# A change to a kernel

A Trainium2 kernel in raw Bass for eight cores. Each change is traced through the code before it is run; then its result is given, and at the end why.

## The inputs

From the reference program:

~~~python
D_MODEL = 1024
BATCH = 1
SEQ = 1024
DEPTH = 1
HY_WIDTH = 768
HY_ORDER = 2
HY_SHORT_CONV = 3
HY_EMB_DIM = 33
HY_FILTER_HIDDEN = 64
HY_FAST_DECAY = 0.3
HY_SLOW_DECAY = 1.5
HY_DECAY_TARGET = 1e-2
HY_MOD_SHIFT = 0.0
HEAD_DIM = 64
HEADS_PER_GROUP = 8
DILATED_GROUPS = ((128, 1), (512, 4), (2048, 16))
N_GROUPS = 3
AT_HEADS = N_GROUPS * HEADS_PER_GROUP
AT_QKV = AT_HEADS * HEAD_DIM
AT_WIDTH = HEADS_PER_GROUP * HEAD_DIM
BAND_BLOCK = 64
NORM_EPS = 1e-6
NEG_INF = -1e30
IN_COLS = 3 * HY_WIDTH + HY_WIDTH + 3 * AT_QKV + AT_WIDTH + 2 * D_MODEL
kernel_name = 'hybrid_hyena_dilated_attn_encoder_block'
_drawn_inputs = setup_inputs
def setup_inputs(seed: int = 0) -> dict:
    key = jax.random.key(seed)
    ks = jax.random.split(key, 20)
    f32 = jnp.float32
    def nrm(k, shape, scale):
        return jax.random.normal(k, shape, f32) * scale
    return {
        'x': nrm(ks[0], (BATCH, SEQ, D_MODEL), 1.0),
        'norm_g': 1.0 + nrm(ks[1], (DEPTH, D_MODEL), 0.05),
        'w_in': nrm(ks[2], (DEPTH, D_MODEL, IN_COLS), D_MODEL ** -0.5),
        'b_in': nrm(ks[3], (DEPTH, IN_COLS), 0.02),
        'conv_w': nrm(ks[4], (DEPTH, HY_SHORT_CONV, 3 * HY_WIDTH), HY_SHORT_CONV ** -0.5),
        'conv_b': nrm(ks[5], (DEPTH, 3 * HY_WIDTH), 0.02),
        'hf_w1': nrm(ks[6], (DEPTH, HY_EMB_DIM, HY_FILTER_HIDDEN), HY_EMB_DIM ** -0.5),
        'hf_b1': nrm(ks[7], (DEPTH, HY_FILTER_HIDDEN), 0.02),
        'hf_w2': nrm(ks[8], (DEPTH, HY_FILTER_HIDDEN, HY_FILTER_HIDDEN), HY_FILTER_HIDDEN ** -0.5),
        'hf_b2': nrm(ks[9], (DEPTH, HY_FILTER_HIDDEN), 0.02),
        'hf_w3': nrm(ks[10], (DEPTH, HY_FILTER_HIDDEN, HY_FILTER_HIDDEN), HY_FILTER_HIDDEN ** -0.5),
        'hf_b3': nrm(ks[11], (DEPTH, HY_FILTER_HIDDEN), 0.02),
        'hf_w4': nrm(ks[12], (DEPTH, HY_FILTER_HIDDEN, HY_ORDER * 2 * HY_WIDTH), 0.02),
        'hf_freq': 1.0 + nrm(ks[13], (DEPTH, HY_FILTER_HIDDEN), 0.05),
        'hy_skip': nrm(ks[14], (DEPTH, HY_ORDER, HY_WIDTH), 0.1),
        'q_norm_g': 1.0 + nrm(ks[15], (DEPTH, HEAD_DIM), 0.05),
        'k_norm_g': 1.0 + nrm(ks[16], (DEPTH, HEAD_DIM), 0.05),
        'w_hy_out': nrm(ks[17], (DEPTH, HY_WIDTH, D_MODEL), HY_WIDTH ** -0.5),
        'w_at_out': nrm(ks[18], (DEPTH, AT_WIDTH, D_MODEL), AT_WIDTH ** -0.5),
        'w_out': nrm(ks[19], (DEPTH, D_MODEL, D_MODEL), D_MODEL ** -0.5),
    }
def setup_inputs(seed=0):
    import zlib
    import numpy as np
    out = dict(_drawn_inputs(seed))
    spreads = {}
    factors = {'hf_b1': 4.566,
     'hf_b2': 4.061,
     'hf_b3': 3.887,
     'q_norm_g': 8.0,
     'k_norm_g': 8.0,
     'hf_freq': 2.681}
    for name, (base, spread) in spreads.items():
        noise = np.random.default_rng([zlib.crc32(name.encode()), seed]).standard_normal(out[name].shape)
        drawn = base * np.exp(spread * noise) if base else spread * noise
        out[name] = jnp.asarray(drawn.astype(out[name].dtype))
    for name, factor in factors.items():
        out[name] = (out[name] * factor).astype(out[name].dtype)
    return out
~~~

## The kernel

This version passes the check below. Parts that the changes do not touch are left out, as marked.

~~~python
from contextlib import ExitStack
import concourse.bass as bass
from concourse import mybir
F32 = mybir.dt.float32
F32R = mybir.dt.float32r
ACT = mybir.ActivationFunctionType
ALU = mybir.AluOpType
CORES = 8
P = 128
D = 1024
S = 1024
KT = D // P
HY = 768
HYT = HY // P
HD = 64
# ... lines 16 to 18 left out
PAIRS = 4
# ... lines 20 to 24 left out
NB_IN = 80
EPS = 1e-6
OWN_STEP = 4
# ... lines 28 to 31 left out
LEFT, RIGHT, OWN, CLASS = 0, 128, 256, 256
# ... lines 33 to 37 left out
NJ, NM = 8, 16
CH = 128
CHUNKS = HY // CH
class Arena:
    def __init__(self, nc, start, end):
        self.nc, self.at, self.end = nc, start, end
    def take(self, name, shape, dt=F32):
        n = 4
        for d in shape[1:]:
            n *= d
        t = self.nc.alloc_sbuf_tensor_at(name, shape, dt, offset=self.at)
        self.at += (n + 31) // 32 * 32
        assert self.at <= self.end, (name, self.at, self.end)
        return t
def sems(ctx, nc, *names):
    return [ctx.enter_context(nc.semaphore(n)) for n in names]
class Panels:
    ELEMS = 2048
    def __init__(self, ctx, nc, name, arena, sources, raw, more=None):
        self.sources = sources
        self.raw = [arena.take(f"{name}_raw{b}", [P, self.ELEMS]) for b in range(raw)]
        if more:
# ... lines 60 to 74 stand in the diff
            eng.wait_ge(self.low_done, u - self.n_raw + 1)
        src = self.sources[u]
        eng.dma_start(self.raw[b][:].rearrange("p (k n) -> p k n", k=src.shape[1]), src).then_inc(self.loaded[b], 16)
    def high(self, act, u, free=None):
# ... lines 79 to 91 stand in the diff
    def __init__(self, ctx, nc, io, at_raw, at_split):
        self.sources = [columns(io[name], 0, D, k, k + 2) for name, k1 in (("w_at_out", PAIRS), ("w_hy_out", HYT), ("w_out", KT)) for k in range(0, k1, 2)]
        size = 4 * Panels.ELEMS
        self.raw = [Arena(nc, at, at + size).take(f"wout_raw{b}", [P, Panels.ELEMS]) for b, at in enumerate(at_raw)]
        self.split = [Arena(nc, at, at + 2 * size).take(f"wout_split{b}", [P, 2, Panels.ELEMS], F32R) for b, at in enumerate(at_split)]
        self.loaded = sems(ctx, nc, "wout_loaded0", "wout_loaded1")
        self.high_done, self.low_done, self.used = sems(ctx, nc, "wout_high", "wout_low", "wout_used")
    def load(self, eng, u):
        if u >= 2:
            eng.wait_ge(self.low_done, u - 1)
        eng.dma_start(self.raw[u % 2][:].rearrange("p (k n) -> p k n", k=2), self.sources[u]).then_inc(self.loaded[u % 2], 16)
    def high(self, act, u):
        act.wait_ge(self.loaded[u % 2], 16 * (u // 2 + 1))
        if self.SLOT[u] in self.SLOT[:u]:
            act.wait_ge(self.used, u - self.SLOT[:u][::-1].index(self.SLOT[u]))
        act.activation(self.split[self.SLOT[u]][:, 0, :], self.raw[u % 2][:], ACT.Copy).then_inc(self.high_done, 1)
    def low(self, dve, u):
        dve.wait_ge(self.high_done, u + 1)
        split = self.split[self.SLOT[u]]
        dve.tensor_tensor(split[:, 1, :], self.raw[u % 2][:], split[:, 0, :].bitcast(F32), ALU.subtract).then_inc(self.low_done, 1)
    def part(self, u, which):
        return self.split[self.SLOT[u]][:, which, :].rearrange("p (k n) -> p k n", k=2)
def columns(w, first, width, k0=0, k1=None):
    return w.rearrange("(k p) n -> p k n", p=P)[:, k0:k1, first:first + width]
def token_sources(a, b):
    return [(a, t * P) if t * P < NAT_A else (b, t * P - NAT_A) for t in range(KT)]
def normalise(nc, ps, keep, arena, over, io):
    xa, xb = keep["xa"], keep["xb"]
    sq, cols_in, cols_p, eps, panels = keep["sq"], keep["cols_in"], keep["cols_p"], keep["eps"], keep["panels"]
# ... lines 121 to 126 left out
    with ExitStack() as ctx:
        x_in = sems(ctx, nc, *[f"x_in{t}" for t in range(KT)])
        gain_in, table_in, scale_in, rows_clear, rows_ready, cols_full, cols_kept, gains_ready = sems(
            ctx, nc, "gain_in", "table_in", "scale_in", "rows_clear", "rows_ready", "cols_full", "cols_kept", "gains_ready")
        eps_ready, squared, root_done, rstd_done, scaled, turned, x_high, x_low = sems(
            ctx, nc, "eps_ready", "squared", "root_done", "rstd_done", "x_scaled", "x_turned", "x_high", "x_low")
        bank = lambda t: ps[:, 2 * (t % 3):2 * (t % 3) + 2, :].rearrange("p a (k n) -> p (a k) n", n=P)
        with nc.Block() as block:
            @block.sync
            def _(sync):
                sync.dma_start(xt[:, 0, :], io["x_nat"][0:P, :]).then_inc(x_in[0], 16)
                sync.dma_start(gain[:], io["norm_g"][0].partition_broadcast(P)).then_inc(gain_in, 16)
# ... lines 139 to 143 left out
            def _(pool):
                pool.memset(eps[:], EPS).then_inc(eps_ready, 1)
                pool.dma_start(sq[:], io["squares"]).then_inc(table_in, 16)
                pool.memset(rows_in[:], 0.0).then_inc(rows_clear, 1)
                pool.memset(rows_p[:], 0.0).then_inc(rows_clear, 1)
                pool.dma_start(keep["q_gain"][:], io["q_scale"]).then_inc(scale_in, 16)
                pool.wait_ge(rows_clear, 2)
                pool.dma_start(rows_in[0:NB_IN, :], io["b_in"].rearrange("a (c p) -> (a c) p", p=P)).then_inc(rows_ready, 16)
# ... lines 152 to 159 left out
            def _(act):
                def square(t):
                    act.wait_ge(x_in[t], 16)
                    if t:
                        act.wait_ge(squared, t)
                    act.activation(ps[:, 6:8, :].rearrange("p a n -> p (a n)"), xt[:, t, :], ACT.Square,
                                   accum_out=stat[:, 0, t:t + 1]).then_inc(squared, 1)
                def root(t):
                    act.wait_ge(squared, t + 1)
                    act.activation(stat[:, 1, t:t + 1], stat[:, 0, t:t + 1], ACT.Sqrt, bias=eps[:], scale=1.0 / D).then_inc(root_done, 1)
                def high(t):
                    dst, col = tiles[t]
                    act.wait_ge(turned, t + 1)
                    act.activation(dst[0][:, :, col:col + P], bank(t), ACT.Copy).then_inc(x_high, 1)
# ... lines 174 to 186 left out
            def _(dve):
# ... lines 188 to 190 left out
                def scale(t):
                    dve.wait_ge(rstd_done, t + 1)
                    dve.scalar_tensor_tensor(xt[:, t, :], xt[:, t, :], stat[:, 2, t:t + 1], gain[:], ALU.mult, ALU.mult).then_inc(scaled, 1)
                def low(t):
                    dst, col = tiles[t]
# ... lines 196 to 214 left out
                dve.tensor_scalar(keep["q_gain"][:], keep["q_gain"][:], cols_p[:, ROW_QG:ROW_QG + 1], None, ALU.mult).then_inc(gains_ready, 1)
            @block.tensor
            def _(pe):
                ident = sq[:, 0, :]
                pe.wait_ge(table_in, 16)
                for t in range(KT):
# ... lines 221 to 225 left out
                    last.then_inc(turned, 1)
# ... lines 227 to 229 left out
                pe.transpose(ps[:, 6, P:2 * P], rows_p[:], ident).then_inc(cols_full, 1)
# ... lines 231 to 236 left out
def hyena_in(nc, ps, keep, arena, later, io, v_tok, x1_tok):
    xa, xb, xe, panels = keep["xa"], keep["xb"], keep["xe"], keep["panels"]
    ident, cols_in, cols_p, h_t, x2g = keep["sq"][:, 0, :], keep["cols_in"], keep["cols_p"], keep["h_t"], keep["x2g"]
# ... lines 240 to 249 left out
    eps = keep["eps"]
    FULL = 2 * HYT
    SIDES = 3 * HYT
    with ExitStack() as ctx:
        tok_out = sems(ctx, nc, "tok_out0", "tok_out1")
        proj_done, bank_free, z_clear, z_ready, conv_step, conv_done, turned, tok_ready = sems(
            ctx, nc, "proj_done", "bank_free", "z_clear", "z_ready", "conv_step", "conv_done", "turned", "tok_ready")
        xe_in0, xe_in1, gain_in, xe_by_act, xe_by_dve, xe_turned = sems(
            ctx, nc, "xe_in0", "xe_in1", "gain_ext_in", "xe_by_act", "xe_by_dve", "xe_turned")
        xe_in = (xe_in0, xe_in1)
        mask_in, mlp_clear, mlp_in, mlp_prod, mlp_step, mlp_done = sems(
            ctx, nc, "mask_in", "mlp_clear", "mlp_in", "mlp_prod", "mlp_step", "mlp_done")
        with nc.Block() as block:
            @block.sync
            def _(sync):
# ... lines 265 to 269 left out
                for h in range(2):
                    sync.dma_start(gain[h][:], io["norm_g"][0][512 * h:512 * h + 512].partition_broadcast(P)).then_inc(gain_in, 16)
# ... lines 272 to 277 left out
            def _(pool):
# ... lines 279 to 283 left out
                for e in range(2):
                    pool.dma_start(h_t[64 * e:64 * e + 33, :], io["z_t"][:, e * S:(e + 1) * S]).then_inc(mlp_in, 16)
                    for n, name in enumerate(("hf_w1", "hf_w2", "hf_w3")):
                        w = io[name]
                        pool.dma_start(hw[64 * e:64 * e + w.shape[0], n, 64 * e:64 * e + HD], w).then_inc(mlp_in, 16)
                for n in range(FULL):
                    pool.wait_ge(tok_ready, n + 1)
                    dst = (v_tok, x1_tok)[n // HYT]
                    i = n % HYT
                    pool.dma_start(dst[i], tok[:, n % 2].rearrange("p j c -> p (j c)")).then_inc(tok_out[n % 2], 16)
# ... lines 294 to 296 left out
            def _(pe):
# ... lines 298 to 318 left out
                def turn(n):
# ... lines 320 to 322 left out
                    if n in MLP_AT:
                        pe.wait_ge(mlp_step, 7 * MLP_AT.index(n) + 1)
                    if n in EXT_AT:
                        pe.wait_ge(xe_by_dve, 4 * EXT_AT.index(n) + 4)
                    rows = zc[:, n % 2, :].rearrange("p (s j) -> p j s", j=NJ)
                    for j in range(NJ):
                        last = pe.transpose(ps[:, 4 + 2 * (n % 2) + j // 4, (j % 4) * P:(j % 4 + 1) * P], rows[:, j], ident)
                    last.then_inc(turned, 1)
# ... lines 331 to 356 left out
            def _(act):
                def evacuate(n):
                    act.wait_ge(proj_done, n + 1)
                    bias = cols_in[:, n:n + 1]
# ... lines 361 to 366 left out
                    act.activation(z[:, n % 2, 1:w + 1], src[:, 0:w], ACT.Identity, bias=bias).then_inc(z_ready, 1)
                    act.wait_ge(z_ready, n + 1)
                    act.sem_inc(bank_free, 1)
                def keep_tokens(n):
                    act.wait_ge(turned, n + 1)
                    if n >= 2:
                        act.wait_ge(tok_out[n % 2], 16 * (n // 2))
                    act.activation(tok[:, n % 2].rearrange("p j n -> p (j n)"),
                                   ps[:, 4 + 2 * (n % 2):6 + 2 * (n % 2), :].rearrange("p a n -> p (a n)"), ACT.Copy).then_inc(tok_ready, 1)
                def square_tile(i):
# ... lines 377 to 384 left out
                    act.activation(stat[:, 1, i:i + 1], stat[:, 0, i:i + 1], ACT.Sqrt, bias=eps[:], scale=1.0 / D).then_inc(xe_by_act, 1)
                def high_tile(i):
                    at = EXT_AT[i]
                    act.wait_ge(xe_turned, i + 1)
                    act.activation(xe[0][:, :, i * P:(i + 1) * P], ps[:, 4 + 2 * (at % 2):6 + 2 * (at % 2), :].rearrange("p a (k n) -> p (a k) n", n=P),
                                   ACT.Copy).then_inc(xe_by_act, 1)
# ... lines 391 to 406 left out
            def _(dve):
                def taps(n, out, sources, count):
                    tap = [cols_p[:, n + 18 * j:n + 18 * j + 1] for j in range(3)]
                    shift = cols_p[:, ROW_CONV_B + n:ROW_CONV_B + n + 1]
                    dve.tensor_scalar(out, sources[0], tap[0], shift, ALU.mult, ALU.add).then_inc(conv_step, 1)
                    dve.wait_ge(conv_step, count + 1)
                    dve.scalar_tensor_tensor(out, sources[1], tap[1], out, ALU.mult, ALU.add).then_inc(conv_step, 1)
                    dve.wait_ge(conv_step, count + 2)
                    dve.scalar_tensor_tensor(out, sources[2], tap[2], out, ALU.mult, ALU.add).then_inc(conv_done, 1)
                def convolve(n):
                    dve.wait_ge(z_ready, n + 1)
                    if n < FULL:
                        if n >= 2:
                            dve.wait_ge(turned, n - 1)
                        taps(n, zc[:, n % 2, :], [z[:, n % 2, j:j + S] for j in range(3)], 2 * n)
                    else:
# ... lines 423 to 425 left out
                        before = z[:, n % 2, 1 + LEFT:1 + LEFT + 1]
                        dve.tensor_tensor(before, before, mask[:], ALU.mult).then_inc(conv_step, 1)
# ... lines 428 to 445 left out
                def scale_tile(i):
# ... lines 447 to 450 left out
                    for h in range(2):
                        x = xt[:, i % 2, 512 * h:512 * h + 512]
                        dve.scalar_tensor_tensor(x, x, stat[:, 2, i:i + 1], gain[h][:], ALU.mult, ALU.mult).then_inc(xe_by_dve, 1)
                def low_tile(i):
                    at = EXT_AT[i]
                    dve.wait_ge(xe_by_act, 3 * i + 3)
                    dve.tensor_tensor(xe[1][:, :, i * P:(i + 1) * P], ps[:, 4 + 2 * (at % 2):6 + 2 * (at % 2), :].rearrange("p a (k n) -> p (a k) n", n=P),
                                      xe[0][:, :, i * P:(i + 1) * P].bitcast(F32), ALU.subtract).then_inc(xe_by_dve, 1)
                for n in range(SIDES):
                    if n % 2 == 0:
                        panels.low(dve, n // 2 + 1)
                    convolve(n)
                    if n + 1 in EXT_AT:
                        scale_tile(EXT_AT.index(n + 1))
                    if n in MLP_AT:
                        mlp_layer(MLP_AT.index(n))
                    if n in EXT_AT:
                        low_tile(EXT_AT.index(n))
def first_column(kind, g):
    return COL_QKV + ("q", "k", "v").index(kind) * 1536 + g * 512
VALUE_TILES = [(0, "a", P * t, P) for t in range(4)] + [(0, "a", 512, 64), (1, "e", CLASS, P), (1, "e", CLASS + P, 64),
# ... lines 472 to 483 stand in the diff
    return (COL_GATE_AT + 512 * n if kind == "gate" else first_column(kind, n)), 512
def in_panels(w):
    out = [columns(w, first, 256) for first in range(0, 3 * HY, 256)]
    for job, part in PANELS:
        first, width = job_columns(*ROW_JOBS[job])
        out.append(columns(w, first, width) if width == 256 else columns(w, first, width, 4 * part, 4 * part + 4))
    return out
def own_inputs(nc, ps, keep, arena, later, io, mix):
# ... lines 492 to 501 stand in the diff
        first_row.append(len(rows))
        if kind in "kv":
            rows += [(job, where, col, width, t) for t, (g, where, col, width) in enumerate(VALUE_TILES) if g == n]
        else:
            rows.append((job, "e", OWN, P, None))
    first_row.append(len(rows))
    kind_of = lambda i: ROW_JOBS[rows[i][0]][0]
# ... lines 509 to 532 stand in the diff
        for _, r in due:
            step("turn", r)
    with ExitStack() as ctx:
        bias_in, half_used, row_full, row_kept, sq_ready, sum_ready, root_ready, recip, normed, turned, k_kept, turn_kept, hy_done, gate_done = sems(
# ... lines 537 to 546 stand in the diff
                return row_full, first_row[job + 1]
            return half_used, sum(part == 0 and ROW_JOBS[job][0] != "hy" for job, part in PANELS[:before + 1])
        with nc.Block() as block:
            @block.sync
            def _(sync):
                for u in range(U0 + panels.n_raw, UNTIL):
                    panels.load(sync, u)
                mix.load_early(sync, panels)
            @block.gpsimd
# ... lines 556 to 564 stand in the diff
                    job, part = PANELS[u - U0]
                    tiles, width = (KT, 256) if kind_of(i) == "hy" else (4, 512)
                    ends = kind_of(i) == "hy" or part == 1
                    if i == first_row[job]:
                        pe.wait_ge(panels.low_done, u + 1)
                    if part == 0 and i >= BANKS:
                        pe.wait_ge(row_kept, i - BANKS + 1)
                    _, where, col, n, _ = rows[i]
                    x = xa if where == "a" else xe
                    for k in range(tiles):
                        for wp, xp in SPLIT:
                            last = pe.matmul(ps[0:n, i % BANKS, 0:width], x[xp][:, 4 * part + k, col:col + n], panels.part(u, wp)[:, k, :],
                                             start=(part == 0 and k == 0 and wp == xp), stop=(ends and k == tiles - 1 and wp == 1))
                    if ends:
                        last.then_inc(row_full, 1)
                    elif i + 1 == first_row[job + 1]:
                        last.then_inc(half_used, 1)
                def turn(r):
                    n = rows[turned_rows[r]][3]
                    i = turned_rows[r]
                    if kind_of(i) == "hy":
                        pe.wait_ge(hy_done, ROW_JOBS[rows[i][0]][1] + 1)
                    else:
                        pe.wait_ge(normed, norm_rows.index(i) + 1)
                    if r >= 2:
                        if kind_of(turned_rows[r - 2]) == "k":
                            pe.wait_ge(k_kept, keys_until(r - 1))
# ... lines 592 to 598 stand in the diff
            @block.scalar
# ... lines 600 to 606 stand in the diff
                        act.wait_ge(row_kept, i + 1)
                        act.activation(g, g, ACT.Silu if n == 0 else ACT.Sigmoid).then_inc(gate_done, 1)
                    elif kind == "hy":
# ... lines 610 to 636 stand in the diff
                        dve.wait_ge(bias_in, 16 * (job + 1))
# ... lines 638 to 657 stand in the diff
                    dve.tensor_tensor(by_head, by_head, norm[0:w, r % RING, 2, :].unsqueeze(2).to_broadcast([w, HEADS, HD]), ALU.mult).then_inc(normed, 1)
                def turn(r):
# ... lines 660 to 672 stand in the diff
    return slice(4 * (j % 2) + j // 2, P, NJ)
class MixInputs:
    def __init__(self, ctx, nc, low, early, io, v_tok, x1_tok):
        self.io, self.v_tok, self.x1_tok = io, v_tok, x1_tok
        at_start = low.at
        self.filt = low.take("filter_mid", [P, NM, 2, CH])
        self.stage_f = low.take("stage_filter", [P, NJ, 2, 2, CH])
        self.spectra = low.take("spectra", [P, 3, 4, 2, 2 * CH])
        at_scores = low.at - 8 * N_KEYS
        at_spectra = low.at - 4 * 3 * 4 * 2 * 2 * CH
        at_folded = low.at
        self.folded = low.take("filter_folded", [P, 4, 2, 2, CH])
        self.dec = low.take("decay_chunk", [P, 4, 4, CH])
        at_tapped = low.at
        self.tapped = low.take("filter_taps", [P, 2, 2, 2, 2, CH])
        at_w4 = low.at
        self.w4 = low.take("w4_all", [P, 2, HY])
# ... lines 690 to 708 left out
        slot = 8 * Panels.ELEMS
# ... lines 710 to 717 left out
        self.dft_in, self.w4_in, self.zero_in, self.v_in, self.x1_in, self.dist_in = sems(ctx, nc, "dft_in", "w4_in", "zero_in", "v_in", "x1_in", "dist_in")
        self.dec_in = sems(ctx, nc, *[f"dec_in{n}" for n in range(4)])
# ... lines 720 to 725 left out
    def load_early(self, eng, panels):
        last = len(panels.sources)
        eng.wait_ge(panels.low_done, last - 2)
        eng.dma_start(self.w4z[0:HD], self.io["w4_zero"]).then_inc(self.zero_in, 16)
        eng.dma_start(self.w4z[HD:HD + 1], self.io["hy_skip"].rearrange("a o c -> a (o c)")).then_inc(self.zero_in, 16)
# ... lines 731 to 733 left out
        for d in range(2):
            eng.dma_start(self.w4[64 * d:64 * d + HD], self.io["hf_w4"].rearrange("k (o d c) -> k d o c", o=2, d=2)[:, d]).then_inc(self.w4_in, 16)
# ... lines 736 to 915 left out
def step_counts():
    order, nth, seen = {}, {}, {}
    def count(*step):
# ... lines 919 to 925 left out
WHOLE = [t for t in range(NV) if VALUE_TILES[t][3] == P]
SHORT = [t for t in range(NV) if VALUE_TILES[t][3] < P]
def attend_and_mix(ctx_all, nc, ps, keep, high, mix, io, out_rows, stored):
    k_t, q_t, val, at_gate, ident, stat = keep["k_t"], keep["q_t"], keep["val"], keep["at_gate"], keep["sq"][:, 0, :], keep["stat"]
# ... lines 930 to 946 left out
    panels = OutPanels(ctx_all, nc, io, (mix.at_raw, at_stage), mix.at_split + [at_mid_t, mix.at_late])
# ... lines 948 to 956 left out
    slots = lambda n: slice(2 * (n % 2), 2 * (n % 2) + 2)
# ... lines 958 to 963 left out
    with ExitStack() as ctx:
        zero_full, zero_ready, taps_full, row_cleared, taps_ready, folded_ready, f_full, f_kept, k_full, k_kept = sems(
# ... lines 966 to 998 left out
        with nc.Block() as block:
            @block.sync
            def _(sync):
# ... lines 1002 to 1005 left out
                def gate():
# ... lines 1007 to 1054 left out
                do = dict(gate=gate, taps=taps, second=second, first=first, inverse=inverse, filter=filter, spectrum=spectrum, load=load, store=store)
# ... lines 1056 to 1058 left out
            def _(pool):
# ... lines 1060 to 1074 left out
                do = dict(taps=taps, first=first, inverse=inverse, filter=filter)
                all_steps(lambda name, *a: do[name](*a) if name in do else None)
            @block.tensor
            def _(pe):
                def score(e):
                    rows, pair = slice(64 * (e % 2), 64 * (e % 2) + 64), e // 2
# ... lines 1081 to 1088 left out
                def turn(e):
# ... lines 1090 to 1092 left out
                    for at, t in enumerate(WHOLE + SHORT):
                        n = VALUE_TILES[t][3]
                        bank, slot = (4 + at // 4, at % 4) if n == P else (6, at - len(WHOLE))
# ... lines 1096 to 1250 left out
                def own(c):
# ... lines 1252 to 1275 left out
                def up(u, *half_of):
                    job = (panels.AT, panels.HY, panels.OUT)[int(u >= panels.HY[0]) + int(u >= panels.OUT[0])]
# ... lines 1278 to 1310 left out
                do = dict(up=up, turn_merged=turn_merged, score=score, turn=turn, weigh=weigh, out=out, zero=zero_taps, taps=taps, filter=filter, spectrum=spectrum, first=first,
# ... lines 1312 to 1314 left out
            def _(act):
# ... lines 1316 to 1319 left out
                def turn(e):
# ... lines 1321 to 1346 left out
                def first(c, o, n):
# ... lines 1348 to 1352 left out
                    act.activation(stages[o][:, 4 * n:4 * n + 4].rearrange("p j h c -> p h j c"),
                                   ps[:, first_bank(c, o, n):first_bank(c, o, n) + 2, :].rearrange("p h (j c) -> p h j c", j=4), ACT.Copy).then_inc(d_kept, 1)
                def inverse(c, s):
# ... lines 1356 to 1360 left out
                    act.activation(mid_t[:, 8 * s:8 * s + 8].rearrange("p (m h) c -> p h m c", h=2),
                                   ps[:, 6:8, :].rearrange("p h (m c) -> p h m c", m=4), ACT.Copy).then_inc(i_kept, 1)
                def own(c):
# ... lines 1364 to 1366 left out
                    act.activation(own_rows[:].rearrange("p (h a) n -> p h (a n)", h=2), ps[:, 6:8, 0:2 * CH], ACT.Copy).then_inc(own_kept, 1)
                def own_last(c):
                    act.wait_ge(y_ready, c + 1)
                    act.activation(y_high[:, c, :], y_own[:], ACT.Copy).then_inc(y_high_done, 1)
                def high(u):
# ... lines 1372 to 1383 left out
                def turn_merged(h):
                    act.wait_ge(m_turned, h + 1)
                    act.activation(m_high[:, 4 * h:4 * h + 4, :].rearrange("p k n -> p (k n)"), ps[:, 6 + h, :], ACT.Copy).then_inc(m_high_done, 1)
                do = dict(high=high, turn_merged=turn_merged, score=score, turn=turn, out=out, filter=filter, spectrum=spectrum, first=first, inverse=inverse, own=own, own_last=own_last)
                all_steps(lambda name, *a: do[name](*a) if name in do else None)
            @block.vector
            def _(dve):
                def score(e):
# ... lines 1392 to 1399 left out
                    dve.tensor_scalar(stat[:, 1, e:e + 1], stat[:, 0, e:e + 1], -HEAD_SLOPE ** (e + 1), None, ALU.mult).then_inc(neg_ready, 1)
                def turn(e):
# ... lines 1402 to 1405 left out
                def gate():
# ... lines 1407 to 1410 left out
                    dve.tensor_tensor(og[:].rearrange("p (e d) -> p e d", d=HD), ps[:, 7, :].rearrange("p (e d) -> p e d", d=HD),
                                      stat[:, 3, :].unsqueeze(2).to_broadcast([P, HEADS, HD]), ALU.mult).then_inc(o_ready, 1)
                    dve.wait_ge(o_ready, 1)
                    dve.tensor_tensor(og[:], og[:], at_gate[:], ALU.mult).then_inc(o_ready, 1)
# ... lines 1415 to 1418 left out
                def zero_taps(o):
# ... lines 1420 to 1422 left out
                    for i in range(ZERO_PARTS):
                        cols = slice(2 * CH * i, 2 * CH * (i + 1))
                        dve.tensor_tensor(zero[32 * i:32 * i + 1, o], ps[0:1, 0:2, :].rearrange("p a n -> p (a n)")[:, cols],
                                          w4z[HD:HD + 1, HY * o + 2 * CH * i:HY * o + 2 * CH * (i + 1)], ALU.add).then_inc(zero_ready, 1)
# ... lines 1427 to 1444 left out
                def second(c, o, g):
# ... lines 1446 to 1448 left out
                    if g == 0:
                        dve.wait_ge(k_kept, 8 * c + 8)
# ... lines 1451 to 1453 left out
                    dve.tensor_tensor(prod.rearrange("p (x k) n -> p x k n", x=2),
                                      ps[:, 4 + g % 2, :].rearrange("p (x n) -> p x n", x=2).unsqueeze(2).to_broadcast([P, 2, 2, 2 * CH]),
                                      spec.unsqueeze(1).to_broadcast([P, 2, 2, 2 * CH]), ALU.mult).then_inc(prod_done, 1)
                    dve.wait_ge(prod_done, at)
                    if o == 0:
                        dve.wait_ge(own_full, latest(("second", c, o, g), "own"))
# ... lines 1460 to 1462 left out
                    dve.tensor_tensor(ybuf[:, g, 1], prod[:, 1], prod[:, 2], ALU.add).then_inc(y_done, 1)
# ... lines 1464 to 1466 left out
                def last_product(c, n):
# ... lines 1468 to 1474 left out
                    dve.tensor_tensor(pairs(u), ps[:, bank:bank + 2, 0:2 * CH].rearrange("p b (a c) -> p b a c", a=2), pairs(x1),
                                      ALU.mult).then_inc(r_used, 1)
                def own_last(c):
# ... lines 1478 to 1480 left out
                    dve.tensor_tensor(y_own[:], ps[:, 5, 0:P], x2g[:, c, :], ALU.mult).then_inc(y_ready, 1)
# ... lines 1482 to 1485 left out
                def gate_at():
                    dve.wait_ge(panels.used, len(panels.AT))
                    dve.wait_ge(x_full, nth["second", CHUNKS - 1, 0, 3])
                    dve.tensor_tensor(merged[:], ps[:, 0:2, :].rearrange("p a n -> p (a n)"), gates[:, D:2 * D], ALU.mult).then_inc(at_gated, 1)
                def merge(h):
# ... lines 1491 to 1495 left out
                    dve.tensor_tensor(branch[:, cols], ps[:, 2 + h, :], gates[:, cols], ALU.mult).then_inc(branch_ready, 1)
                    dve.wait_ge(branch_ready, h + 1)
                    dve.tensor_tensor(merged[:, cols], merged[:, cols], branch[:, cols], ALU.add).then_inc(merged_ready, 1)
# ... lines 1499 to 1506 left out
                def store():
                    for h in range(2):
                        cols = slice(512 * h, 512 * h + 512)
                        dve.wait_ge(sum_full, h + 1)
                        dve.tensor_tensor(x_own[:, cols], ps[:, h, :], x_own[:, cols], ALU.add).then_inc(o_added, 1)
                do = dict(low=low, gate_at=gate_at, merge=merge, turn_merged=turn_merged, store=store, score=score, turn=turn, gate=gate, out=out, zero=zero_taps, taps=taps, second=second, last=last_product, own_last=own_last)
                all_steps(lambda name, *a: do[name](*a) if name in do else None)
def program(nc, io, out):
    v_tok = nc.dram_tensor("v_tok_d", (CHUNKS, P, NJ * CH), F32).ap()
    x1_tok = nc.dram_tensor("x1_tok_d", (CHUNKS, P, NJ * CH), F32).ap()
    end = nc.sbuf_usable_end
    end_in = (end - 4 * Panels.ELEMS) // 64 * 64
    with ExitStack() as ctx:
        [stored] = sems(ctx, nc, "stored")
        ps = ctx.enter_context(nc.psum_tensor("psum", [P, 8, 512], F32))
        base = (nc.sbuf_base + 63) // 64 * 64
        kept = Arena(nc, base, end)
        keep = {"sq": kept.take("squares_sb", [P, 2, P]), "cols_in": kept.take("cols_in", [P, NB_IN]),
                "cols_p": kept.take("cols_p", [P, ROWS_P]), "eps": kept.take("eps_sb", [P, 1]),
                "q_gain": kept.take("q_gain", [P, PAIRS]), "stat": kept.take("softmax_stat", [P, 4, HEADS]),
                "x2g": kept.take("x2_gated", [P, HYT, P]), "h_t": kept.take("h_t", [P, S])}
        written_later = kept.at
        keep |= {"o_parts": [kept.take(f"o_{n}", [P, PAIRS, P], F32R) for n in ("high", "low")],
                "y_parts": [kept.take(f"y_{n}", [P, HYT, P], F32R) for n in ("high", "low")]}
        main = Arena(nc, kept.at, end)
        start = main.at
        keep["xa"] = [main.take(f"xa_{n}", [P, KT, NAT_A], F32R) for n in ("high", "low")]
        at_ext = main.at
        keep["xe"] = [main.take(f"xe_{n}", [P, KT, EXT], F32R) for n in ("high", "low")]
        keep["panels"] = Panels(ctx, nc, "win", main, in_panels(io["w_in"]), 2, Arena(nc, end_in, end))
        after = main.at
        keep["xb"] = [main.take(f"xb_{n}", [P, KT, NAT_B], F32R) for n in ("high", "low")]
        normalise(nc, ps, keep, Arena(nc, main.at, end_in), Arena(nc, at_ext, after), io)
        hyena_in(nc, ps, keep, Arena(nc, main.at, end_in), Arena(nc, written_later, start), io, v_tok, x1_tok)
        own = Arena(nc, after, end_in)
        keep["mix"] = own.take("mixing_gates", [P, 2 * D])
# ... lines 1543 to 1551 stand in the diff
        attend_and_mix(ctx, nc, ps, keep, Arena(nc, after_gates, end), mix, io, out, stored)
def transform_tables():
    import math
    import numpy as np
    f32 = np.float32
    bq = np.arange(8)
    tau = 2.0 * np.pi
    a = np.arange(16)
    def times(j):
        return (64 * a[None, :] + 8 * bq[:, None] + j).reshape(-1)
    def inverse(k1, c, n):
        angle = tau * k1 * n / 2048.0
        sign = np.where((n // 64) % 2, -1.0, 1.0)
        return np.where(k1 > 0, np.where(c == 0, 2 * np.cos(angle), -2 * np.sin(angle)), np.where(c == 0, 1.0, sign)) / 2048.0
    col_b, col_c, col_m = (x.reshape(-1) for x in np.meshgrid(bq, np.arange(2), np.arange(8), indexing="ij"))
    m1 = np.zeros((8, 2, 128, 128))
    i2 = np.zeros((8, 2, 128, 128))
    for j in range(8):
# ... lines 1570 to 1598 left out
    rows = (8 * (2 * bb + c) + 4 * (jj % 2) + jj // 2).argsort()
# ... lines 1600 to 1636 left out
    pair = np.kron(np.eye(2), np.ones((64, 64)))
# ... lines 1638 to 1650 left out
def kernel(**inputs):
# ... lines 1652 to 1666 left out
    for core in range(CORES):
        back, r = divmod(core, OWN_STEP)
        x = given["x"][0][::-1] if back else given["x"][0]
        own = OWN_STEP * np.arange(S // OWN_STEP) + r
        rows = np.concatenate([np.maximum(own[:128] - 1, 0), own[:128] + 1, own])
# ... lines 1672 to 1679 left out
    io = {k[3:]: nc.dram_tensor(k, a.shape, _mybir.dt.from_np(a.dtype), kind="ExternalInput").ap() for k, a in maps[0].items()}
# ... lines 1681 to 1684 left out
    for core in range(CORES):
        back, r = divmod(core, OWN_STEP)
        own = OWN_STEP * np.arange(P) + r
        y[0, S - 1 - own if back else own] = results[core]["out_rows"]
    return y
~~~

## The check

Each version is built for the chip and then run in the instruction-level simulator with its race detector on. The run must end, and the outputs must be finite and agree with the reference within bounds. A version can fail by a data race, a semaphore race, a deadlock, NaN or inf, wrong values, a read of memory that it has not written, or a refusal by the build. The simulator fills memory that was never written with NaN and refuses most reads of bytes that still belong to an earlier tile.

## Change 1, to the kernel above

~~~diff
--- before.py
+++ after.py
@@ -60,15 +60,13 @@
             self.raw.append(more.take(f"{name}_raw{raw}", [P, self.ELEMS]))
         self.n_raw = len(self.raw)
         self.split = [arena.take(f"{name}_split{b}", [P, 2, self.ELEMS], F32R) for b in range(2)]
-        self.name, self.wide_from = name, len(sources)
+        self.split = [(t[:, 0, :], t[:, 1, :]) for t in self.split]
+        self.name, self.slots = name, PANEL_SLOTS
         self.loaded = sems(ctx, nc, *[f"{name}_loaded{b}" for b in range(self.n_raw)])
         self.high_done, self.low_done = sems(ctx, nc, f"{name}_high", f"{name}_low")
-    def widen(self, arena, first, count):
-        assert first % 2 == 0
-        self.wide_from = first
-        self.split += [arena.take(f"{self.name}_split{2 + b}", [P, 2, self.ELEMS], F32R) for b in range(count)]
-    def slot(self, u):
-        return self.split[u % 2 if u < self.wide_from else (u - self.wide_from) % len(self.split)]
+    def add_split(self, high, low):
+        at = len(self.split)
+        self.split.append(tuple(a.take(f"{self.name}_split{at}_{part}", [P, self.ELEMS], F32R)[:] for part, a in (("high", high), ("low", low))))
     def load(self, eng, u):
         b = u % self.n_raw
         if u >= self.n_raw:
@@ -79,13 +77,13 @@
         act.wait_ge(self.loaded[u % self.n_raw], 16 * (u // self.n_raw + 1))
         if free:
             act.wait_ge(*free)
-        act.activation(self.slot(u)[:, 0, :], self.raw[u % self.n_raw][:], ACT.Copy).then_inc(self.high_done, 1)
+        act.activation(self.split[self.slots[u]][0], self.raw[u % self.n_raw][:], ACT.Copy).then_inc(self.high_done, 1)
     def low(self, dve, u):
         dve.wait_ge(self.high_done, u + 1)
-        dve.tensor_tensor(self.slot(u)[:, 1, :], self.raw[u % self.n_raw][:], self.slot(u)[:, 0, :].bitcast(F32),
+        dve.tensor_tensor(self.split[self.slots[u]][1], self.raw[u % self.n_raw][:], self.split[self.slots[u]][0].bitcast(F32),
                           ALU.subtract).then_inc(self.low_done, 1)
     def part(self, u, which):
-        return self.slot(u)[:, which, :].rearrange("p (k n) -> p k n", k=self.sources[u].shape[1])
+        return self.split[self.slots[u]][which].rearrange("p (k n) -> p k n", k=self.sources[u].shape[1])
 class OutPanels:
     SLOT = (2, 0, 1, 2, 0, 1, 2, 3, 4)
     AT, HY, OUT = range(0, 2), range(2, 5), range(5, 9)
@@ -472,12 +470,18 @@
                                                           (2, "e", CLASS, P), (2, "e", CLASS + P, P)]
 NV = len(VALUE_TILES)
 KEY_COLUMNS = [0, 128, 256, 384, 512, 576, 704, 768, 896]
-ROW_JOBS = ([("k", 0), ("k", 1), ("hy", 0), ("v", 0), ("k", 2), ("q", 0), ("v", 1), ("q", 1), ("v", 2), ("hy", 1), ("q", 2), ("hy", 2)] +
-            [("gate", n) for n in range(5)])
-NATURAL_JOBS = 4
+ROW_JOBS = [("k", 0), ("q", 0), ("v", 0), ("q", 1), ("hy", 0), ("k", 1), ("q", 2), ("hy", 1), ("k", 2), ("gate", 0), ("v", 1), ("gate", 1),
+            ("hy", 2), ("v", 2), ("gate", 2), ("gate", 3), ("gate", 4)]
+LAST_NATURAL = ROW_JOBS.index(("v", 0))
 BASE_PANELS = 3 * HYT // 2
 PANELS = [(job, part) for job, (kind, _) in enumerate(ROW_JOBS) for part in range(1 if kind == "hy" else 2)]
-WIDE_FROM = BASE_PANELS + next(i for i, (job, _) in enumerate(PANELS) if job == NATURAL_JOBS)
+def panel_slots():
+    first = BASE_PANELS % 2
+    natural = PANELS.index((LAST_NATURAL, 1)) + 1
+    own = [(first, 2, 1 - first)[n % 3] for n in range(natural)]
+    old = sorted((0, 1), key=lambda b: max(n for n in range(natural) if own[n] == b))
+    return [u % 2 for u in range(BASE_PANELS)] + own + [(*old, 3, 4, 5)[n % 5] for n in range(len(PANELS) - natural)]
+PANEL_SLOTS = panel_slots()
 def job_columns(kind, n):
     if kind == "hy":
         return COL_GATE_HY + 256 * n, 256
@@ -492,10 +496,10 @@
     xa, xe, panels, ident, cols_p, eps = keep["xa"], keep["xe"], keep["panels"], keep["sq"][:, 0, :], keep["cols_p"], keep["eps"]
     k_t, q_t, val, x2g = keep["k_t"], keep["q_t"], keep["val"], keep["x2g"]
     RING, LAG = 4, 3
-    bias = arena.take("row_bias", [P, 512])
+    bias = [arena.take("row_bias_a", [P, 512]), later.take("row_bias_b", [P, 512])]
     norm = arena.take("qk_norm", [P, RING, 3, HEADS])
     raw = later.take("qk_rows", [P, RING, 512])
-    squares = later.take("qk_squares", [P, 512])
+    squares = ps[:, 5, :]
     gate_of = lambda n: keep["mix"][:, 512 * (n - 1):512 * n] if n else keep["at_gate"][:]
     rows, first_row = [], []
     for job, (kind, n) in enumerate(ROW_JOBS):
@@ -509,24 +513,30 @@
     turned_rows = [i for i in range(len(rows)) if kind_of(i) in ("k", "q", "hy")]
     norm_rows = [i for i in turned_rows if kind_of(i) != "hy"]
     keys_until = lambda r: sum(kind_of(i) == "k" for i in turned_rows[:r])
-    BANKS = 6
-    U0, UNTIL, WIDE = BASE_PANELS, BASE_PANELS + len(PANELS), panels.wide_from
-    N_SPLIT = len(panels.split)
+    BANKS, TURN_BANK = 5, 6
+    U0, UNTIL = BASE_PANELS, BASE_PANELS + len(PANELS)
+    def used_before(at):
+        before = [n for n in range(at) if PANEL_SLOTS[U0 + n] == PANEL_SLOTS[U0 + at]]
+        return before[-1] if before else PANELS.index((LAST_NATURAL, 1)) if PANEL_SLOTS[U0 + at] >= 3 else None
     def all_jobs(step):
-        ahead, due, unit = U0, [], 0
+        ahead, due, unit, started = 1, [], 0, None
         for at, (job, part) in enumerate(PANELS):
-            u = U0 + at
-            until = min(u + (3 if u >= WIDE else 1), UNTIL - 1)
-            for split in range(ahead + 1, until + 1):
-                step("split", split)
-            ahead = max(ahead, until)
-            ends = at + 1 == len(PANELS) or PANELS[at + 1][0] != job
+            while ahead < min(at + 4, len(PANELS)) and (used_before(ahead) is None or used_before(ahead) < at):
+                step("split", U0 + ahead)
+                ahead += 1
+            ends = part == 1 or ROW_JOBS[job][0] == "hy"
             for i in range(first_row[job], first_row[job + 1]):
-                step("product", u, i)
+                step("product", U0 + at, i)
                 if ends:
-                    step("keep", i)
-                    if i in turned_rows:
-                        due.append((unit + LAG, turned_rows.index(i)))
+                    step("add", i)
+                if started is not None:
+                    step("scale", started)
+                    started = None
+                if ends and i in norm_rows:
+                    step("square", i)
+                    started = i
+                if ends and i in turned_rows:
+                    due.append((unit + LAG, turned_rows.index(i)))
                 while due and due[0][0] <= unit:
                     step("turn", due.pop(0)[1])
                 unit += 1
@@ -537,10 +547,8 @@
             ctx, nc, "row_bias_in", "half_used", "row_full", "row_kept", "qk_sq_ready", "qk_sum_ready", "qk_root_ready", "qk_recip", "qk_normed",
             "qk_turned", "keys_kept", "turned_kept", "hy_gate_done", "gate_done")
         def free(u):
-            if WIDE + 2 <= u < WIDE + N_SPLIT:
-                return row_full, first_row[NATURAL_JOBS]
-            before = u - (N_SPLIT if u >= WIDE + 2 else 2) - U0
-            if before < 0:
+            before = used_before(u - U0)
+            if before is None:
                 return None
             job, part = PANELS[before]
             if part or ROW_JOBS[job][0] == "hy":
@@ -556,9 +564,9 @@
             def _(pool):
                 for job, (kind, n) in enumerate(ROW_JOBS):
                     first, width = job_columns(kind, n)
-                    if job:
-                        pool.wait_ge(row_kept, first_row[job])
-                    pool.dma_start(bias[:, 0:width], io["b_in"][0][first:first + width].partition_broadcast(P)).then_inc(bias_in, 16)
+                    if job > 1:
+                        pool.wait_ge(row_kept, first_row[job - 1])
+                    pool.dma_start(bias[job % 2][:, 0:width], io["b_in"][0][first:first + width].partition_broadcast(P)).then_inc(bias_in, 16)
             @block.tensor
             def _(pe):
                 def product(u, i):
@@ -592,7 +600,7 @@
                         else:
                             pe.wait_ge(turn_kept, r - 1 - keys_until(r - 1))
                     for pair in range(2 if kind_of(i) == "hy" else PAIRS):
-                        last = pe.transpose(ps[:, BANKS + r % 2, pair * P:pair * P + n], raw[0:n, r % RING, pair * P:(pair + 1) * P], ident[0:n, 0:n])
+                        last = pe.transpose(ps[:, TURN_BANK + r % 2, pair * P:pair * P + n], raw[0:n, r % RING, pair * P:(pair + 1) * P], ident[0:n, 0:n])
                     last.then_inc(turned, 1)
                 do = dict(product=product, turn=turn)
                 all_jobs(lambda name, *a: do[name](*a) if name in do else None)
@@ -600,7 +608,7 @@
             def _(act):
                 def split(u):
                     panels.high(act, u, free(u))
-                def keep_row(i):
+                def add(i):
                     kind, n = ROW_JOBS[rows[i][0]]
                     if kind == "gate":
                         g = gate_of(n)
@@ -610,27 +618,27 @@
                         x = raw[:, turned_rows.index(i) % RING, 0:256]
                         act.wait_ge(row_kept, i + 1)
                         act.activation(x, x, ACT.Silu).then_inc(hy_done, 1)
-                    elif kind != "v":
-                        r, w, at = turned_rows.index(i), rows[i][3], norm_rows.index(i)
-                        act.wait_ge(row_kept, i + 1)
-                        if at:
-                            act.wait_ge(sum_ready, at)
-                        act.activation(squares[0:w, :], raw[0:w, r % RING, :], ACT.Square).then_inc(sq_ready, 1)
-                        act.wait_ge(sum_ready, at + 1)
-                        act.activation(norm[0:w, r % RING, 1, :], norm[0:w, r % RING, 0, :], ACT.Sqrt, bias=eps[0:w], scale=1.0 / HD).then_inc(root_ready, 1)
+                def square(i):
+                    r, w, at = turned_rows.index(i), rows[i][3], norm_rows.index(i)
+                    act.wait_ge(row_kept, i + 1)
+                    if at:
+                        act.wait_ge(sum_ready, at)
+                    act.activation(squares[0:w, :], raw[0:w, r % RING, :], ACT.Square).then_inc(sq_ready, 1)
+                    act.wait_ge(sum_ready, at + 1)
+                    act.activation(norm[0:w, r % RING, 1, :], norm[0:w, r % RING, 0, :], ACT.Sqrt, bias=eps[0:w], scale=1.0 / HD).then_inc(root_ready, 1)
                 def turn(r):
                     _, _, _, n, t = rows[turned_rows[r]]
                     if t is not None:
                         act.wait_ge(turned, r + 1)
-                        act.activation(k_t[:, :, KEY_COLUMNS[t]:KEY_COLUMNS[t] + n], ps[:, BANKS + r % 2, :].rearrange("p (a n) -> p a n", a=PAIRS)[:, :, 0:n],
+                        act.activation(k_t[:, :, KEY_COLUMNS[t]:KEY_COLUMNS[t] + n], ps[:, TURN_BANK + r % 2, :].rearrange("p (a n) -> p a n", a=PAIRS)[:, :, 0:n],
                                        ACT.Copy, scale=cols_p[:, ROW_KG:ROW_KG + 1]).then_inc(k_kept, 1)
-                do = dict(split=split, keep=keep_row, turn=turn)
+                do = dict(split=split, add=add, square=square, turn=turn)
                 all_jobs(lambda name, *a: do[name](*a) if name in do else None)
             @block.vector
             def _(dve):
                 def split(u):
                     panels.low(dve, u)
-                def keep_row(i):
+                def add(i):
                     job, _, _, w, t = rows[i]
                     kind, n = ROW_JOBS[job]
                     if i == first_row[job]:
@@ -638,20 +646,22 @@
                     dve.wait_ge(row_full, i + 1)
                     if kind in ("v", "gate"):
                         dst = val[0:w, t, :] if kind == "v" else gate_of(n)
-                        dve.tensor_tensor(dst, ps[0:w, i % BANKS, :], bias[0:w, :], ALU.add).then_inc(row_kept, 1)
+                        dve.tensor_tensor(dst, ps[0:w, i % BANKS, :], bias[job % 2][0:w, :], ALU.add).then_inc(row_kept, 1)
                         return
                     r = turned_rows.index(i)
                     if r >= RING:
                         dve.wait_ge(turned, r - RING + 1)
                     if kind == "hy":
-                        dve.tensor_tensor(raw[:, r % RING, 0:256], ps[:, i % BANKS, 0:256], bias[:, 0:256], ALU.add).then_inc(row_kept, 1)
+                        dve.tensor_tensor(raw[:, r % RING, 0:256], ps[:, i % BANKS, 0:256], bias[job % 2][:, 0:256], ALU.add).then_inc(row_kept, 1)
                         return
-                    at = norm_rows.index(i)
-                    x = raw[0:w, r % RING, :]
-                    by_head = x.rearrange("p (e d) -> p e d", d=HD)
-                    dve.tensor_tensor(x, ps[0:w, i % BANKS, :], bias[0:w, :], ALU.add).then_inc(row_kept, 1)
+                    dve.tensor_tensor(raw[0:w, r % RING, :], ps[0:w, i % BANKS, :], bias[job % 2][0:w, :], ALU.add).then_inc(row_kept, 1)
+                def square(i):
+                    r, w, at = turned_rows.index(i), rows[i][3], norm_rows.index(i)
                     dve.wait_ge(sq_ready, at + 1)
                     dve.tensor_reduce(norm[0:w, r % RING, 0, :], squares[0:w, :].rearrange("p (e d) -> p e d", d=HD), mybir.AxisListType.X, ALU.add).then_inc(sum_ready, 1)
+                def scale(i):
+                    r, w, at = turned_rows.index(i), rows[i][3], norm_rows.index(i)
+                    by_head = raw[0:w, r % RING, :].rearrange("p (e d) -> p e d", d=HD)
                     dve.wait_ge(root_ready, at + 1)
                     dve.reciprocal(norm[0:w, r % RING, 2, :], norm[0:w, r % RING, 1, :]).then_inc(recip, 1)
                     dve.wait_ge(recip, at + 1)
@@ -660,13 +670,13 @@
                     kind, g = ROW_JOBS[rows[turned_rows[r]][0]]
                     if kind == "q":
                         dve.wait_ge(turned, r + 1)
-                        dve.tensor_tensor(q_t[:, :, g, :], ps[:, BANKS + r % 2, :].rearrange("p (a n) -> p a n", a=PAIRS),
+                        dve.tensor_tensor(q_t[:, :, g, :], ps[:, TURN_BANK + r % 2, :].rearrange("p (a n) -> p a n", a=PAIRS),
                                           keep["q_gain"][:].unsqueeze(2).to_broadcast([P, PAIRS, P]), ALU.mult).then_inc(turn_kept, 1)
                     elif kind == "hy":
                         dve.wait_ge(turned, r + 1)
                         x = x2g[:, 2 * g:2 * g + 2, :]
-                        dve.tensor_tensor(x, x, ps[:, BANKS + r % 2, 0:2 * P].rearrange("p (a n) -> p a n", a=2), ALU.mult).then_inc(turn_kept, 1)
-                do = dict(split=split, keep=keep_row, turn=turn)
+                        dve.tensor_tensor(x, x, ps[:, TURN_BANK + r % 2, 0:2 * P].rearrange("p (a n) -> p a n", a=2), ALU.mult).then_inc(turn_kept, 1)
+                do = dict(split=split, add=add, square=square, scale=scale, turn=turn)
                 all_jobs(lambda name, *a: do[name](*a) if name in do else None)
 EVEN, ODD = (0, 2, 4, 6), (1, 3, 5, 7)
 def class_rows(j):
@@ -1543,9 +1553,13 @@
         after_gates = own.at
         keep["k_t"] = own.take("keys_t", [P, PAIRS, N_KEYS])
         keep["q_t"] = own.take("queries_t", [P, PAIRS, GROUPS, P])
+        at_values = own.at + 4 * 512 * 5
         keep["val"] = own.take("values", [P, NV, 512])
         keep["at_gate"] = own.take("attention_gate", [P, 512])
-        keep["panels"].widen(Arena(nc, start, after), WIDE_FROM, 3)
+        keep["panels"].add_split(Arena(nc, after, after_gates), Arena(nc, at_values, at_values + 4 * 512 * 4))
+        natural = Arena(nc, start, at_ext)
+        for _ in range(3):
+            keep["panels"].add_split(natural, natural)
         raw_at = after - 4 * Panels.ELEMS * (2 + 2 * 2)
         mix = MixInputs(ctx, nc, Arena(nc, start, after), (raw_at, raw_at + 4 * Panels.ELEMS, end_in), io, v_tok, x1_tok)
         own_inputs(nc, ps, keep, own, Arena(nc, written_later, kept.at), io, mix)
~~~

### Trace

1. The hunks, in order.
- `Panels`: `widen` and `slot` go. `split` becomes a list of (high, low) pairs, `add_split` appends to it, and `PANEL_SLOTS` gives the index.
- Job tables: `ROW_JOBS` is reordered and `panel_slots()` is new.
- `own_inputs` buffers: `bias` becomes two buffers, the second in `later`. `squares` moves from SBUF to PSUM bank 5.
- Schedule: `BANKS` goes from 6 to 5 and `TURN_BANK` is 6. `used_before` is new; `all_jobs` and `free` are rewritten. "keep" splits into "add", "square" and "scale".
- Pool: bias loads run one job further ahead, still on `bias_in`.
- PE, ACT, DVE: bank names, `bias[job % 2]` and the split steps.
- `program`: slot 2 lies over `mixing_gates` and `values`; slots 3 to 5 lie over `xa`.

2. Slots by hand. `BASE_PANELS` is 3*6//2 = 9. The jobs give 31 panels; the natural ones are k0, q0, v0, panels 0 to 5. `first` = 1, so `own` = 1, 2, 0, 1, 2, 0. The last uses are slot 1 at panel 3 and slot 0 at panel 5, so `old` = (1, 0). Panels 6 to 10 take 1, 0, 3, 4, 5, and the cycle repeats. Panel 0 keeps slot 1 = 9 % 2, where `hyena_in` splits it (`panels.low(dve, n // 2 + 1)` reaches 9 at n = 16). The schedule then starts at `ahead = 1`, which agrees.

3. Are the slots free when rewritten? Panel 6 (slot 1) returns panel 3, giving `row_full, first_row[2]`. Panels 8, 9 and 10 have no earlier use and slot >= 3, so they return panel 5, the end of v0, giving `row_full, first_row[3]`. Every "a" row (group 0 of k and v) belongs to jobs 0 to 2, so `xa` is dead by then. Panels 1 and 2 get None: slot 2 lies on bytes of the previous block, and slot 0 was last read there. The old code also left its first reuse to the block boundary, with None for panel 10 of the whole list; what the builder does at a block's end is not printed.

4. Does slot 2 meet its overlaid tensors? High occupies 8192 bytes, exactly `[P, 2 * D]`. Low starts at `4 * 512 * 5`, value tile 5, and covers tiles 5 to 8. Slot 2 serves panels 1 and 4 only. v0 writes tiles 0 to 4. Tiles 5 and up are written by v1 and v2, and `mix` first by gate 1; each such `add` waits `row_full, i + 1` of a row issued on the PE queue after v0, and matmuls complete in program order. No overlap in time.

5. Space. `later` spans `o_parts` 4096 plus `y_parts` 6144 = 10240 bytes. The takes are `row_bias_b` 2048 plus `qk_rows` 8192 = 10240: an exact fit, all multiples of 32. Slots 3 to 5 need 3*16384 = 49152 between `start` and `at_ext`. `NAT_A` is on an unprinted line, so the limit cannot be formed; the former three wide slots began at the same `start` with the same total, while `xe` just after `xa` was still being read, which points to enough room.

6. PSUM. Products use banks 0 to 4, squares bank 5, turns 6 and 7. ACT writes `squares` as float32, 512 columns, one bank, as the Trainium skill allows for ScalarE. DVE reduces it after `sq_ready, at + 1`, and the next Square waits `sum_ready, at`. Bank 5 never has both engines at once. Each DVE instruction takes at most one PSUM tensor input. `pe.wait_ge(row_kept, i - BANKS + 1)` uses the new 5, so bank reuse matches.

7. Can the delayed "scale" starve "turn"? Row r is added at unit u and squared; its scale comes at u + 1 after that unit's add, and its turn at u + 3. The ring has 4 entries: the add of row r + 4 falls at u + 4 or later and waits `turned, r - RING + 1`, whose PE step stands earlier in the list. ACT's square waits on DVE's reduce, which follows DVE's scale of the previous row, which needs only the previous root. No cycle. The final rows are gates, so no scale is left pending.

8. Split order. `ahead < at + 4` and `used_before(ahead) < at`: a split is emitted only after the product step of the former user. Panel `at` always qualifies by its own step, so each product finds its split earlier in all the queues. Raw reuse still waits `low_done`.

9. The bias loads. `if job > 1: pool.wait_ge(row_kept, first_row[job - 1])`. Job 2 overwrites `bias[0]` once the rows of job 0 are kept, so buffer reuse is right. But all loads raise one semaphore: `.then_inc(bias_in, 16)`. Trip 0: job 0 is issued with no wait. Trip 1: job 1 is issued with no wait either. Two loads are now in flight, and DVE's first add waits `dve.wait_ge(bias_in, 16 * (job + 1))`, that is 16. Does anything stop job 1's increments counting toward that 16?

10. Formerly each `job >= 1` waited `row_kept, first_row[job]`. That value needs the adds of job - 1, and the first of those followed its own `bias_in` wait. So load job - 1 had fully landed before load job was issued: one in flight. The wait is now one job shorter. Middle trip, job 5: Pool waits `first_row[4]`, the adds of jobs 0 to 3. Job 4's load may still be flying, and its DVE wait of 80 can be met by some of job 4's increments plus some of job 5's. Last trip, job 16: the same with job 15.

11. Does issue order save it? Both come from Pool. The Trainium skill's DMA page says that a DMA's engines each post their own +1, that completion is not ordered between DMAs, and that two DMAs in flight sharing one semaphore can pass an intermediate wait early; it asks for one semaphore per in-flight slot. Elsewhere this kernel does that: `x_in{t}`, `tok_out0`/`tok_out1`, `loaded[b]`. Shared ones such as `mlp_in` are harmless if waited at their total, a line not printed. `bias_in` is waited at 16, 32, and so on, so nothing closes this. The consequence would be reading `bias[0]` before it has landed.

12. Ranking. Slots, overlays, banks and the deferred scale close on their lines. The fault met first is at the very first row: the wait for 16 on `bias_in` can be met by increments of either of two unordered loads. The code allows this on every schedule, even if values come out right. The forecast is a semaphore race. The remaining doubt is whether the detector treats two loads from one queue as ordered.

Verdict before the run: it fails with a semaphore race (chance of passing: 10 in 100).

### Result

The version failed with a semaphore race.

~~~text
SemaphoreRace: DVE (I-3242) waits for semaphore $162 row_bias_in >= 16, which can be met by Pool (I-2183) (incremented it to 16) and also by Pool (I-2184) (incremented it to 32): on hardware the wait may pass after either.
~~~

## Trying a fix

Steps 9 to 11 found this: I-2183 and I-2184 are the Pool loads of jobs 0 and 1, both issued without a wait and both raising `row_bias_in`. DVE's I-3242 waits for 16, which parts of either load can fill. One semaphore for each of the two bias buffers keeps the prefetch.

~~~diff
--- before.py
+++ after.py
@@ -544,6 +544,7 @@
             step("turn", r)
     with ExitStack() as ctx:
-        bias_in, half_used, row_full, row_kept, sq_ready, sum_ready, root_ready, recip, normed, turned, k_kept, turn_kept, hy_done, gate_done = sems(
-            ctx, nc, "row_bias_in", "half_used", "row_full", "row_kept", "qk_sq_ready", "qk_sum_ready", "qk_root_ready", "qk_recip", "qk_normed",
+        bias_in = sems(ctx, nc, "row_bias_in0", "row_bias_in1")
+        half_used, row_full, row_kept, sq_ready, sum_ready, root_ready, recip, normed, turned, k_kept, turn_kept, hy_done, gate_done = sems(
+            ctx, nc, "half_used", "row_full", "row_kept", "qk_sq_ready", "qk_sum_ready", "qk_root_ready", "qk_recip", "qk_normed",
             "qk_turned", "keys_kept", "turned_kept", "hy_gate_done", "gate_done")
         def free(u):
@@ -567,5 +568,5 @@
                     if job > 1:
                         pool.wait_ge(row_kept, first_row[job - 1])
-                    pool.dma_start(bias[job % 2][:, 0:width], io["b_in"][0][first:first + width].partition_broadcast(P)).then_inc(bias_in, 16)
+                    pool.dma_start(bias[job % 2][:, 0:width], io["b_in"][0][first:first + width].partition_broadcast(P)).then_inc(bias_in[job % 2], 16)
             @block.tensor
             def _(pe):
@@ -643,5 +644,5 @@
                     kind, n = ROW_JOBS[job]
                     if i == first_row[job]:
-                        dve.wait_ge(bias_in, 16 * (job + 1))
+                        dve.wait_ge(bias_in[job % 2], 16 * (job // 2 + 1))
                     dve.wait_ge(row_full, i + 1)
                     if kind in ("v", "gate"):
~~~

Load `job` is issued after `row_kept` reaches `first_row[job - 1]`, so after the adds of job - 2, whose first add waited for the previous load on the same semaphore. Each semaphore has one load in flight. Counts are 16 * (job // 2 + 1): job 16 waits for 144 after nine even loads, job 15 for 128. One semaphore is added. What remains is a fault hidden by the first, likeliest where `load_early` overlays the panels' raw buffers on lines not printed. Chance of passing: 84 in 100.

The patched version passed the check.

The run confirms that two semaphores close the race, and the check finds no fault behind it; it was not run on a chip. The patch cures the fault and keeps the two bias buffers and the earlier load. It costs one more semaphore and gives up no overlap. The forecast's worry over `load_early` was a guess at unprinted lines, and no fault showed there. No other printed place needs mending.

## Why change 1 failed

The rule is in the Trainium skill's DMA page: a load's engines post their increments separately, completion across DMAs is not ordered, and two DMAs in flight on one semaphore can let an intermediate wait pass early.

Before the change, `pool.wait_ge(row_kept, first_row[job])` kept one load in flight, because that count needs an add that had itself waited for the previous load.

By the same page a chip could add a bias that has not fully landed; not run.

The trace in hindsight. The forecast was right, and steps 9 to 11 decided it. Step 5 compared `xa`'s room with the older wide slots because `NAT_A` is unprinted, and step 3 left the reuse across the block boundary to the builder. Both rested on unprinted matter, and the patched version, with the same slots, settles them for the simulator. Step 12's doubt, whether the detector treats two loads from one queue as ordered, is settled by the message: it does not.

To carry over. When a change issues a DMA one buffer further ahead, check whether its completion semaphore is still shared: a wait for an intermediate multiple of 16 is safe only if every increment that it does not count is ordered after the wait, or after the increments that it counts. Issue order on one queue gives neither.
